# A change to a kernel

A Trainium2 kernel in Tile. Each change is traced through the code before it is run; then its result is given, and at the end why.

## The inputs

From the reference program:

~~~python
D_MODEL = 2048
BATCH = 1
SEQ = 256
DEPTH = 2
D_MIX = D_MODEL
GROUP_W = D_MIX // 4
LRU_W = GROUP_W
LRU_BLOCKS = 8
LRU_BLOCK_W = LRU_W // LRU_BLOCKS
LRU_CONV = 4
LRU_C = 8.0
ATT_HEADS = 8
ATT_KV_HEADS = 2
ATT_GROUP = ATT_HEADS // ATT_KV_HEADS
ATT_HEAD_DIM = GROUP_W // ATT_HEADS
ROPE_AXIS = ATT_HEAD_DIM // 2
ROPE_THETA = 10000.0
Q_BLOCK = 128
GRID_W = 64
HY_W = GROUP_W
HY_CONV = 3
HY_ORDER = 2
HY_BANDS = 8
HY_EMB = 2 * HY_BANDS + 1
HY_FFN = 64
HY_TARGET = 1e-2
HY_FAST_DECAY = 0.3
HY_SLOW_DECAY = 1.5
ML_HEADS = 4
ML_HEAD_DIM = GROUP_W // ML_HEADS
ML_CHUNK = 128
D_FF = -(-8 * D_MODEL // 768) * 256
EPS = 1e-6
IN_SIZES = (LRU_W, LRU_W, ATT_HEADS * ATT_HEAD_DIM, ATT_KV_HEADS * ATT_HEAD_DIM, ATT_KV_HEADS * ATT_HEAD_DIM, 3 * HY_W, GROUP_W, GROUP_W, GROUP_W, GROUP_W, 4 * ML_HEADS)
D_IN = sum(IN_SIZES)
kernel_name = 'hybrid_parallel_group_encoder'
~~~

The reference program's inputs, by name, type and shape:

~~~text
x: float32 [1, 256, 2048]
c: float32 [1, 2048]
w_in: float32 [2, 2048, 5392]
b_in: float32 [2, 5392]
w_out: float32 [2, 2048, 2048]
norm_mix_g: float32 [2, 2048]
norm_ffn_g: float32 [2, 2048]
ada_w: float32 [2, 2048, 12288]
ada_b: float32 [2, 12288]
lru_conv_w: float32 [2, 4, 512]
lru_conv_b: float32 [2, 512]
lru_wa: float32 [2, 2, 8, 64, 64]
lru_ba: float32 [2, 2, 512]
lru_wx: float32 [2, 2, 8, 64, 64]
lru_bx: float32 [2, 2, 512]
lru_lambda: float32 [2, 2, 512]
att_q_norm_g: float32 [2, 64]
att_k_norm_g: float32 [2, 64]
hy_conv_w: float32 [2, 3, 1536]
hy_conv_b: float32 [2, 1536]
hy_w1: float32 [2, 17, 64]
hy_b1: float32 [2, 64]
hy_w2: float32 [2, 64, 64]
hy_b2: float32 [2, 64]
hy_w3: float32 [2, 64, 2048]
hy_sin_freq: float32 [2, 64]
hy_decay: float32 [2, 2048]
hy_skip: float32 [2, 2, 512]
ml_norm_g: float32 [2, 512]
ffn_w1: float32 [2, 2048, 5632]
ffn_w3: float32 [2, 2048, 5632]
ffn_w2: float32 [2, 5632, 2048]
final_g: float32 [2048]
~~~

## The kernel

This version passes the check below. Parts that the changes do not touch are left out, as marked.

~~~python
import math
from contextlib import ExitStack
import numpy as np
import concourse.bacc as bacc
import concourse.bass as bass
import concourse.tile as tile
from concourse import mybir
from concourse.bass_utils import run_bass_kernel_spmd
F32 = mybir.dt.float32
F32R = mybir.dt.float32r
AF = mybir.ActivationFunctionType
ALU = mybir.AluOpType
AX = mybir.AxisListType
PSUM = bass.MemoryType.PSUM
P = 128
DEPTH = 2
D = 2048
T = 256
KT = D // P
DFF = 5632
FB = DFF // P
EPS = 1e-6
PARTS = ((0, 15), (15, 30), (30, 44))
BIG = 1e30
_W = dict(b_in=43, nmix=16, nffn=16, ada_b=96, lcw=16, lcb=4, lba=8, lbx=8, lam=8, qg=1, kg=1,
          hcw=36, hcb=12, skip=8, mlg=4, hb1=1, hb2=1, hsf=1, fin=16)
COL = {}
# ... lines 28 to 31 left out
NPAR = _o
_A_X, _A_G, _B_Q, _B_K, _B_V, _C_U, _D_Q, _D_K, _D_V, _D_O, _GATES = (
    0, 512, 1024, 1536, 1664, 1792, 3328, 3840, 4352, 4864, 5376)
def _in_columns():
    c = np.arange(P)
    blocks = []
    for half in range(2):
        for part in range(3):
            for i in range(2):
                blocks.append(_C_U + part * 512 + (half * 2 + i) * P + c)
    for base in (_D_Q, _D_K, _D_V):
        blocks += [base + i * P + c for i in range(4)]
    for i in range(4):
        blocks.append(np.concatenate([_B_Q + 64 * i + np.arange(64), _B_Q + 64 * (i + 4) + np.arange(64)]))
    blocks += [_B_K + c, _B_V + c]
    blocks += [_A_X + i * P + c for i in range(4)]
# ... lines 48 to 50 left out
IN_BLOCKS = _in_columns()
GATE_ROWS = np.concatenate([np.arange(4), 32 + np.arange(4), 64 + np.arange(4), 96 + np.arange(4)])
GATE_COLS = np.concatenate([_GATES + np.arange(4), _GATES + 8 + np.arange(4),
                            _GATES + 4 + np.arange(4), _GATES + 12 + np.arange(4)])
def _out_rows():
    r = [1024 + np.arange(1024)]
    for i in range(4):
        r += [512 + 64 * i + np.arange(64), 512 + 64 * (i + 4) + np.arange(64)]
    return np.concatenate(r + [np.arange(512)])
OUT_ROWS = _out_rows()
def _constants():
    f = np.float32
    c = {}
    c["ident"] = np.eye(P, dtype=f)
    misc = np.zeros((P, 16), f)
    misc[:, 0] = 1.0
# ... lines 67 to 84 left out
    col = np.tile(np.arange(64, dtype=f), T // 64)
# ... lines 86 to 114 left out
    fwd[:, T] = alt
    dft = np.zeros((P, 5, 512))
    for tt in range(2):
        dft[:, tt] = fwd[tt * P:(tt + 1) * P]
        dft[:, 2, tt * T:(tt + 1) * T] = var[tt * P:(tt + 1) * P].reshape(P, T)
    g = np.zeros((512, T))
    g[:T] = 2.0 * np.cos(w).T / 512.0
# ... lines 122 to 124 left out
    for i in range(2):
        dft[:, 3 + i, :T] = g[i * P:(i + 1) * P]
        dft[:, 3 + i, T:] = g[T + i * P:T + (i + 1) * P]
    c["dft"] = dft.astype(f)
    bands = np.linspace(1e-4, 7, 8, dtype=f)
    ang = (f(2.0 * math.pi) * pos / f(T))[:, None] * bands
# ... lines 131 to 133 left out
def _layout(i):
    a = {k: np.asarray(v) for k, v in i.items()}
    o = {}
    o["xT"] = a["x"][0].T.reshape(KT, P, T).transpose(1, 0, 2)
    o["c"] = a["c"]
    win = a["w_in"]
    sel = win[:, :, IN_BLOCKS.reshape(-1)].reshape(DEPTH, KT, P, 21, 256)
    o["w_in"] = sel.transpose(0, 3, 2, 1, 4)
    gate = np.zeros((DEPTH, D, P), win.dtype)
    gate[:, :, GATE_ROWS] = win[:, :, GATE_COLS]
    o["w_gate"] = gate.reshape(DEPTH, KT, P, P).transpose(0, 2, 1, 3)
    o["w_out"] = a["w_out"][:, OUT_ROWS].reshape(DEPTH, KT, P, 8, 256).transpose(0, 3, 2, 1, 4)
    w13 = np.stack([a["ffn_w1"], a["ffn_w3"]], axis=2).reshape(DEPTH, KT, P, 2, FB, P)
    o["w13"] = w13.transpose(0, 4, 2, 1, 3, 5).reshape(DEPTH, FB, P, KT, 256)
    o["w2"] = a["ffn_w2"].reshape(DEPTH, FB, P, 8, 256).transpose(0, 3, 2, 1, 4)
    o["ada"] = a["ada_w"].transpose(0, 2, 1).reshape(DEPTH, 96, P, D)
    def cols(v):
        return v.reshape(-1, P).T
    par = np.zeros((P, DEPTH, NPAR), np.float32)
    for l in range(DEPTH):
        def put(name, v):
            par[:v.shape[0], l, COL[name]:COL[name] + v.shape[1]] = v
# ... lines 156 to 158 left out
        put("b_in", b.T)
        put("nmix", cols(a["norm_mix_g"][l]))
        put("nffn", cols(a["norm_ffn_g"][l]))
        put("ada_b", cols(a["ada_b"][l]))
        put("lcw", cols(a["lru_conv_w"][l]))
        put("lcb", cols(a["lru_conv_b"][l]))
        put("lba", cols(a["lru_ba"][l]))
        put("lbx", cols(a["lru_bx"][l]))
        put("lam", cols(a["lru_lambda"][l]))
        put("qg", np.tile(a["att_q_norm_g"][l], 2)[:, None])
        put("kg", np.tile(a["att_k_norm_g"][l], 2)[:, None])
        put("hcw", cols(a["hy_conv_w"][l]))
        put("hcb", cols(a["hy_conv_b"][l]))
        put("skip", cols(a["hy_skip"][l]))
        put("mlg", cols(a["ml_norm_g"][l]))
        put("hb1", a["hy_b1"][l][:, None])
        put("hb2", a["hy_b2"][l][:, None])
        put("hsf", a["hy_sin_freq"][l][:, None])
        put("fin", cols(a["final_g"]))
    o["par"] = par
    lg = np.zeros((DEPTH, P, 2, 2, 4, P), np.float32)
    for k, name in enumerate(("lru_wa", "lru_wx")):
        w = a[name]
        for b in range(8):
            h = 64 * (b % 2)
            lg[:, h:h + 64, k, :, b // 2, h:h + 64] = w[:, :, b].transpose(0, 2, 1, 3)
    o["lru_w"] = lg.reshape(DEPTH, P, 16 * P)
    o["hy_w1"] = a["hy_w1"]
    o["hy_w2"] = a["hy_w2"]
    o["hy_w3"] = a["hy_w3"]
    o["hy_decay"] = a["hy_decay"]
    for k, v in _constants().items():
        o["k_" + k] = v
    return {k: np.ascontiguousarray(v) for k, v in o.items()}
LEAD, OUT_LEAD = 3, 5
class Lazy:
    def __init__(self, n, make):
        self.n, self.make, self.made = n, make, []
    def __len__(self):
        return self.n
    def __getitem__(self, k):
        while len(self.made) <= k:
            self.made.append(self.make(len(self.made)))
        return self.made[k]
class Net:
    NRAW, NHL, NADA = 5, 3, 2
    BUFS = dict(h=16, y=16, p=8, s=11, e=5)
    TAGS = dict(h="h", hw="h", dec="h", w3="h", pl="h",
                dft="y", spec="y", sl="y", yc="y", yd="y", yb="y", ya="y", g="y", lr="y", li="y", ad="p",
                p="p",
                he="s", hz="s", vt="s", hn="s", mask="s", gs="s", bs="s", ve="s", ht="s", hd="s",
                rope="s", perm="s", avt="s", aq="s", lw="s", xc="s", lh="s", lb="s",
                hsq="e", hs="e", ta="e", tb="e", me="e", pe="e", pt="e", lt="e")
    def __init__(self, ctx, tc, d):
        self.tc, self.nc, self.d = tc, tc.nc, d
        self.n = 0
        self.last = None
        e = ctx.enter_context
        self.cp = e(tc.tile_pool(name="cp", bufs=1))
        self.wp = e(tc.tile_pool(name="wp", bufs=self.NHL))
        self.sp = e(tc.tile_pool(name="sp", bufs=1))
        self.tp = e(tc.tile_pool(name="tp", bufs=5))
        self.yp = e(tc.tile_pool(name="yp", bufs=12))
        self.pa = e(tc.tile_pool(name="pa", bufs=3, space=PSUM))
        self.pm = e(tc.tile_pool(name="pm", bufs=5, space=PSUM))
        nc = self.nc
        self.par = self.cp.tile([P, DEPTH, NPAR], F32, name="par")
        nc.sync.dma_start(self.par, d["par"])
        self.ident = self.cp.tile([P, P], F32, name="ident")
        nc.sync.dma_start(self.ident, d["k_ident"])
        self.misc = self.cp.tile([P, 16], F32, name="misc")
        nc.sync.dma_start(self.misc, d["k_misc"])
        self.one = self.misc[:, 0:1]
    def nm(self, s):
        self.n += 1
        return f"{s}_{self.n}"
    def slot(self, s, dt=F32):
        tag = self.TAGS[s]
        return self.sp.tile([P, 512], dt, tag=tag, name=self.nm(s), bufs=self.BUFS[tag])
    def tmp(self, s, tag="tmp"):
        return self.tp.tile([P, T], F32, tag=tag, name=self.nm(s))
    def mtmp(self, s):
        return self.tmp(s, "mtmp")
    def tiny(self, n, s="v", tag="tiny"):
        t = self.yp.tile([P, 20], F32, tag=tag, name=self.nm(s))
        return t[:, :n]
    def bank(self, s="m"):
        return self.pm.tile([P, 512], F32, tag="m", name=self.nm(s))
    def pc(self, l, name, i=0, n=1):
        c = COL[name] + i
        return self.par[:, l, c:c + n]
    def load(self, dst, src):
        if self.last is None:
            self.nc.sync.dma_start(dst, src)
        else:
            with self.tc.issue_after(self.last):
                self.nc.sync.dma_start(dst, src)
    def weights(self, items):
        self.items = items
        self.n_dma = self.n_split = self.n_use = 0
        self.raw, self.hl = {}, {}
    def _load(self):
        ap, n = self.items[self.n_dma]
        t = self.wp.tile([P, 1024], F32, tag="raw", name=self.nm("raw"), bufs=self.NRAW)
        self.last = self.nc.sync.dma_start(t[:, :n], ap).ins
        self.raw[self.n_dma] = t
        self.n_dma += 1
    def _split(self):
        k = self.n_split
        n = self.items[k][1]
        t = self.raw.pop(k)
        with self.tc.high_priority(offset=1500):
            hi = self.wp.tile([P, 1024], F32R, tag="hi", name=self.nm("hi"))
            lo = self.wp.tile([P, 1024], F32R, tag="lo", name=self.nm("lo"))
            self.nc.scalar.activation(hi[:, :n], t[:, :n], AF.Copy)
            self.nc.vector.tensor_tensor(lo[:, :n], t[:, :n], hi[:, :n].bitcast(F32), ALU.subtract)
        self.hl[k] = (hi, lo)
        self.n_split += 1
    def next_weights(self):
        k = self.n_use
        while self.n_dma < min(len(self.items), k + self.NRAW):
            self._load()
        while self.n_split < min(len(self.items), k + self.NHL):
            self._split()
        self.n_use += 1
        return self.hl.pop(k)
    def abank(self):
        return self.pa.tile([P, 512], F32, tag="a", name=self.nm("a"))
    def product(self, banks, acts, m):
        mm = self.nc.tensor.matmul
        nk = len(acts)
        per = 8 // m
        for done in range(0, nk, per):
            use = [acts[done + i] for i in range(min(per, nk - done))]
            for ps in banks:
                hi, lo = self.next_weights()
                for i, a in enumerate(use):
                    for b in range(m):
                        o = ps[:, b * T:(b + 1) * T]
                        c = slice((i * m + b) * P, (i * m + b + 1) * P)
                        first = done + i == 0
                        last = done + i == nk - 1
                        mm(o, hi[:, c], a[:, :T], start=first and b == 0, stop=False, skip_group_check=True)
                        mm(o, hi[:, c], a[:, T:], start=False, stop=False, skip_group_check=True)
                        mm(o, lo[:, c], a[:, :T], start=False, stop=last, skip_group_check=True)
    def products(self, n, lead, acts):
        banks = [self.abank() if i < 3 else self.bank("a") for i in range(lead)]
        self.product(banks, acts, 2)
        yield from banks
        for _ in range(n - lead):
            ps = self.abank()
            self.product([ps], acts, 2)
            yield ps
    def split(self, dst, src):
        self.nc.scalar.activation(dst[:, :T], src, AF.Copy)
        self.nc.vector.tensor_tensor(dst[:, T:], src, dst[:, :T].bitcast(F32), ALU.subtract)
    def ada_init(self, order):
        nc = self.nc
        self.cb = self.cp.tile([P, D], F32, name="cb")
        nc.sync.dma_start(self.cb, self.d["c"].to_broadcast([P, D]))
        nc.scalar.activation(self.cb, self.cb, AF.Silu)
        self.mod = [self.cp.tile([P, 96], F32, name=f"mod{l}") for l in range(DEPTH)]
        self.acc = [self.cp.tile([P, 96, 2], F32, name=f"acc{l}") for l in range(DEPTH)]
        self.ada_items = [(l, b, h) for l, b in order for h in range(2)]
        self.ada_at = 0
        self.part = self.cp.tile([P, 32, 2], F32, name="part")
        self.ada_left = 0.0
    def ada(self, n, wide=False):
        nc = self.nc
        self.ada_left += n
        while self.ada_left >= 0.999 and self.ada_at < len(self.ada_items):
            self.ada_left -= 1
            l, b, h = self.ada_items[self.ada_at]
            self.ada_at += 1
            if wide and self.ada_at % 3:
                for q in range(2):
                    c = slice(h * 1024 + q * 512, h * 1024 + q * 512 + 512)
                    t = self.slot("ad")
                    self.load(t, self.d["ada"][l, b, :, c])
                    nc.vector.scalar_tensor_tensor(t, t, 1.0, self.cb[:, c], ALU.mult, ALU.mult,
                                                   accum_out=self.part[:, b, q:q + 1])
                nc.vector.tensor_tensor(self.acc[l][:, b, h:h + 1], self.part[:, b, 0:1], self.part[:, b, 1:2], ALU.add)
                if h == 1:
                    self.ada_sum(l, b)
                continue
            t = self.wp.tile([P, 1024], F32, tag="ada", name=self.nm("ada"), bufs=self.NADA)
            self.load(t, self.d["ada"][l, b, :, h * 1024:(h + 1) * 1024])
            nc.vector.scalar_tensor_tensor(t, t, 1.0, self.cb[:, h * 1024:(h + 1) * 1024], ALU.mult, ALU.mult,
                                           accum_out=self.acc[l][:, b, h:h + 1])
            if h == 1:
                self.ada_sum(l, b)
    def ada_sum(self, l, b):
        self.nc.vector.scalar_tensor_tensor(self.mod[l][:, b:b + 1], self.acc[l][:, b, 0:1], self.acc[l][:, b, 1:2],
                                            self.pc(l, "ada_b", b), ALU.add, ALU.add)
    def modc(self, l, j, k=0, n=1):
        return self.mod[l][:, j * 16 + k:j * 16 + k + n]
    def rsqrt(self, v, n):
        nc = self.nc
        r, a = self.tiny(n, "r"), self.tiny(n, "a")
        nc.scalar.activation(a, v, AF.Sqrt)
        nc.vector.reciprocal(r, a)
        b, c = self.tiny(n, "b"), self.tiny(n, "c")
        nc.vector.tensor_tensor(b, r, r, ALU.mult)
        nc.vector.scalar_tensor_tensor(b, b, -0.5, v, ALU.mult, ALU.mult)
        nc.vector.scalar_tensor_tensor(c, b, 1.5, r, ALU.add, ALU.mult)
        return c
    def square(self, k):
        nc = self.nc
        if k == 0:
            self.sq = self.cp.tile([P, T], F32, tag="sq", name=self.nm("sq"))
            nc.scalar.activation(self.sq, self.x[0], AF.Square)
            self.sqs = [self.sq]
            return
        t = self.tmp("sq")
        nc.scalar.activation(t, self.x[k], AF.Square)
        if k < KT - 2:
            nc.gpsimd.tensor_tensor(self.sq, self.sq, t, ALU.add)
        else:
            self.sqs.append(t)
    def rstd(self):
        nc = self.nc
        ps = self.bank("ss")
        for n, sq in enumerate(self.sqs):
            for tt in range(2):
                nc.tensor.matmul(ps[:, tt:tt + 1], sq[:, tt * P:(tt + 1) * P], self.one, start=n + tt == 0, stop=n == 2,
                                 skip_group_check=True)
        v, r = self.tiny(2), self.tiny(2)
        nc.vector.tensor_scalar(v, ps[:, :2], 1.0 / D, EPS, ALU.mult, ALU.add)
        nc.gpsimd.tensor_tensor(r, v, self.misc[:, 6:8], ALU.pow)
        pb = self.bank("rb")
        for tt in range(2):
            nc.tensor.transpose(pb[:, tt * P:(tt + 1) * P], r[:, tt:tt + 1].to_broadcast([P, P]), self.ident)
        return pb[:, :T]
    def norm(self, l, gname, jsh, jsc):
        nc = self.nc
        rb = self.rstd()
        def make(k):
            if self.first:
                self.ada(4, wide=True)
                self.first = k < KT - 1
            g = self.tiny(1, "g", "tinyn")
            nc.vector.scalar_tensor_tensor(g, self.modc(l, jsc, k), 1.0, self.pc(l, gname, k), ALU.add, ALU.mult)
            t = self.tmp("h")
            nc.vector.scalar_tensor_tensor(t, self.x[k], g, rb, ALU.mult, ALU.mult)
            h = self.slot("h", F32R)
            sh = self.modc(l, jsh, k)
            nc.scalar.activation(h[:, :T], t, AF.Identity, bias=sh)
            nc.vector.scalar_tensor_tensor(h[:, T:], t, sh, h[:, :T].bitcast(F32), ALU.add, ALU.subtract)
            return h
        return Lazy(KT, make)
    def dft(self):
        k = []
        for i in range(5):
            t = self.slot("dft")
            self.load(t, self.d["k_dft"][:, i])
            k.append(t)
        return k
    def sine(self, ps, b, sf):
        nc = self.nc
        z, n = self.mtmp("z"), self.mtmp("n")
        hi = float(np.float32(2 * math.pi))
        lo = float(2 * math.pi - np.float64(np.float32(2 * math.pi)))
        magic = 1.5 * 2.0 ** 23
        q = slice(0, 64)
        nc.vector.tensor_scalar(z[q], ps, b[q], sf[q], ALU.add, ALU.mult)
        nc.vector.tensor_scalar(n[q], z[q], 1.0 / (2 * math.pi), magic, ALU.mult, ALU.add)
        nc.vector.tensor_scalar(n[q], n[q], magic, None, ALU.subtract)
        nc.vector.scalar_tensor_tensor(z[q], n[q], -hi, z[q], ALU.mult, ALU.add)
        nc.vector.scalar_tensor_tensor(z[q], n[q], -lo, z[q], ALU.mult, ALU.add)
        nc.vector.tensor_scalar(z[q], z[q], 3.1415925, -3.1415925, ALU.min, ALU.max)
        h = self.mtmp("sin")
        nc.scalar.activation(h[q], z[q], AF.Sin)
        return h
    def spectra(self):
        nc, d = self.nc, self.d
        ft = self.mtmp("feat")
        nc.sync.dma_start(ft[:17, :], d["k_feat"])
        w, dc, w3 = [], [], {}
        for l in range(DEPTH):
            w.append(self.slot("hw"))
            nc.sync.dma_start(w[l][:17, 0:64], d["hy_w1"][l])
            nc.sync.dma_start(w[l][:64, 64:128], d["hy_w2"][l])
        for l in range(DEPTH):
            dc.append(self.slot("dec"))
            nc.sync.dma_start(dc[l][:4, :], d["hy_decay"][l].rearrange("(q c) -> q c", q=4))
            nc.scalar.activation(dc[l][:4, :], dc[l][:4, :], AF.Abs)
            for q in range(4):
                w3[l, q] = self.slot("w3")
                nc.sync.dma_start(w3[l, q][:64, :], d["hy_w3"][l, :, q * 512:(q + 1) * 512])
        dft = self.dft()
        h = [ft[:17, :]] * DEPTH
        for c, n, b in ((0, 17, "hb1"), (64, 64, "hb2")):
            for l in range(DEPTH):
                ps = self.bank()
                nc.tensor.matmul(ps[:64, :T], w[l][:n, c:c + 64], h[l], start=True, stop=True)
                h[l] = self.sine(ps[:64, :T], self.pc(l, b), self.pc(l, "hsf"))[:64, :]
        self.kept = nc.dram_tensor("spectra", (DEPTH, 2, 2, 3, P, 512), F32, kind="Internal").ap()
        self.rs = [[None, None] for _ in range(DEPTH)]
        for l in range(DEPTH):
            both = [self.spectrum(l, o, dft, h[l], w3, dc[l]) for o in range(2)]
            while both:
                both = [g for g in both if next(g, self) is not self]
    def spectrum(self, l, o, dft, h2, w3, dc):
        nc = self.nc
        hs = {}
        sq = self.slot("hsq")
        for dr in range(2):
            q = o * 2 + dr
            dec = self.bank()
            nc.tensor.matmul(dec, self.ident[:4, q:q + 1].to_broadcast([4, P]), dc[:4, :], start=True, stop=True)
            yield
            for tt in range(2):
                ps = self.bank()
                nc.tensor.matmul(ps, h2[:, tt * P:(tt + 1) * P], w3[l, q][:64, :], start=True, stop=True)
                e = self.slot("he")
                nc.scalar.activation(e, dec, AF.Exp, scale=self.misc[:, 4 + tt:5 + tt])
                nc.vector.tensor_tensor(e, ps, e, ALU.mult)
                hs[dr, tt] = e
                if dr == 0 and tt == 0:
                    nc.scalar.activation(sq, e, AF.Square)
                else:
                    s = self.slot("hs")
                    nc.scalar.activation(s, e, AF.Square)
                    nc.gpsimd.tensor_tensor(sq, sq, s, ALU.add)
                yield
        pl, mi = {}, {}
        for tt in range(2):
            f, b = hs[0, tt], hs[1, tt]
            m, mn = self.misc[:, 3 - 3 * tt:4 - 3 * tt], self.misc[:, 8 + tt:9 + tt]
            pl[tt], mi[tt] = self.slot("pl"), b
            nc.vector.scalar_tensor_tensor(pl[tt], b, m, f, ALU.mult, ALU.add)
            nc.vector.scalar_tensor_tensor(b, b, mn, f, ALU.mult, ALU.add)
            yield
        def tf(cols, src, tiles):
            ps = self.bank()
            for tt in range(2):
                nc.tensor.matmul(ps, cols(tt), src[tt], start=tt == 0, stop=tt == 1)
            for k, c in tiles:
                for hf in range(2):
                    if (k, hf) not in sl:
                        sl[k, hf] = self.slot("sl")
                    nc.scalar.activation(sl[k, hf][:, c * T:(c + 1) * T], ps[:, hf * T:(hf + 1) * T], AF.Copy)
        sl = {}
        tf(lambda tt: dft[tt][:, 0:P], pl, [(0, 0)])
        yield
        tf(lambda tt: dft[2][:, tt * T:tt * T + P], mi, [(0, 1), (1, 0)])
        yield
        tf(lambda tt: dft[2][:, tt * T + P:tt * T + T], pl, [(1, 1)])
        yield
        tf(lambda tt: dft[tt][:, P:2 * P], pl, [(2, 0)])
        yield
        tf(lambda tt: dft[tt][:, 3 * P:4 * P], mi, [(2, 1)])
        for (k, hf), t in sl.items():
            nc.scalar.dma_start(self.kept[l, hf, o, k], t)
        ps = self.bank()
        for ci in range(4):
            nc.tensor.matmul(ps[:, ci:ci + 1], sq[:, ci * P:(ci + 1) * P], self.one, start=True, stop=True)
        v = self.tiny(4)
        nc.vector.tensor_scalar(v, ps[:, :4], EPS, None, ALU.add)
        self.rs[l][o] = self.rsqrt(v, 4)
        yield
    def spectra_of(self, l, hf):
        s = []
        for o in range(2):
            s.append([self.slot("spec") for _ in range(3)])
            for k in range(3):
                self.load(s[o][k], self.kept[l, hf, o, k])
        return s
    def taps(self, src, dst, w, b, left):
        nc = self.nc
        nc.scalar.activation(dst, src, AF.Identity, bias=b, scale=w[left])
        for j, wj in enumerate(w):
            s = left - j
            if s > 0:
                nc.vector.scalar_tensor_tensor(dst[:, s:], src[:, :T - s], wj, dst[:, s:], ALU.mult, ALU.add)
            elif s < 0:
                nc.vector.scalar_tensor_tensor(dst[:, :s], src[:, -s:], wj, dst[:, :s], ALU.mult, ALU.add)
    def hyena(self, l, hf, pv, dft, spec, rs):
        nc = self.nc
        z = []
        for part in range(3):
            dst = self.slot("hz")
            for ci in range(2):
                ch = part * 4 + hf * 2 + ci
                self.taps(pv[part][:, ci * T:(ci + 1) * T], dst[:, ci * T:(ci + 1) * T],
                          [self.pc(l, "hcw", j * 12 + ch) for j in range(3)], self.pc(l, "hcb", ch), 1)
            z.append(dst)
        cur = z[0]
        for o in range(2):
            pt = self.bank()
            for tt in range(2):
                for ci in range(2):
                    nc.tensor.transpose(pt[:, tt * T + ci * P:tt * T + (ci + 1) * P],
                                        cur[:, ci * T + tt * P:ci * T + (tt + 1) * P], self.ident)
            vt = self.slot("vt")
            nc.scalar.activation(vt, pt, AF.Copy)
            ys = []
            for i in range(2):
                pu = self.bank()
                for c, base in ((0, 0), (1, 2)):
                    for tt in range(2):
                        nc.tensor.matmul(pu[:, c * T:(c + 1) * T], dft[tt][:, (base + i) * P:(base + i + 1) * P],
                                         vt[:, tt * T:(tt + 1) * T], start=tt == 0, stop=tt == 1)
                ta, tb = self.slot("ta"), self.slot("tb")
# ... lines 563 to 570 left out
                nc.gpsimd.tensor_tensor(tb[:, :T], tb[:, :T], tb[:, T:], ALU.add)
                ys.append((ta, tb))
            py = self.bank()
            nxt = self.slot("hn")
            for ci in range(2):
                o_ = py[:, ci * T:(ci + 1) * T]
                for i in range(2):
                    for c in range(2):
                        nc.tensor.matmul(o_, ys[i][c][:, ci * P:(ci + 1) * P],
                                         dft[3 + i][:, c * T:(c + 1) * T], start=(i, c) == (0, 0), stop=(i, c) == (1, 1))
                n_ = nxt[:, ci * T:(ci + 1) * T]
                nc.scalar.activation(n_, cur[:, ci * T:(ci + 1) * T], AF.Copy, scale=self.pc(l, "skip", o * 4 + hf * 2 + ci))
# ... lines 583 to 587 left out
        for ci in range(2):
            y = self.slot("yc", F32R)
            self.split(y, cur[:, ci * T:(ci + 1) * T])
            out.append(y)
        return out
    def attention(self, l, pq, pkv):
# ... lines 594 to 600 left out
        for tt in range(2):
            nc.tensor.transpose(pt[:, tt * P:(tt + 1) * P], pkv[:, T + tt * P:T + (tt + 1) * P], self.ident)
        vt = self.slot("avt")
        nc.scalar.activation(vt[:, :T], pt[:, :T], AF.Copy)
        ps = self.bank()
        for i in range(5):
            sq = self.mtmp("asq")
            nc.scalar.activation(sq, src[i], AF.Square)
            for tt in range(2):
                c = tt * 10 + i * 2
                nc.tensor.matmul(ps[:, c:c + 2], sq[:, tt * P:(tt + 1) * P], self.misc[:, 1:3], start=True, stop=True)
        v = self.tiny(20)
        nc.vector.tensor_scalar(v, ps[:, :20], 1.0 / 64, EPS, ALU.mult, ALU.add)
        r = self.rsqrt(v, 20)
        ps = self.bank()
        for tt in range(2):
            nc.tensor.transpose(ps[:10, tt * P:(tt + 1) * P], r[:, tt * 10:tt * 10 + 10], self.ident)
        rt = self.mtmp("rt")
        nc.scalar.activation(rt[:10, :], ps[:10, :T], AF.Copy)
        rot = []
        for i in (4, 0, 1, 2, 3):
            pb = self.bank()
            nc.tensor.matmul(pb[:, :T], perm[(i + 1) // 4][:10, (i + 1) % 4 * P:((i + 1) % 4 + 1) * P], rt[:10, :],
                             start=True, stop=True)
            q, a = self.slot("aq"), self.mtmp("aa")
            nc.vector.scalar_tensor_tensor(q[:, :T], src[i], self.pc(l, "kg" if i == 4 else "qg"), pb[:, :T],
                                           ALU.mult, ALU.mult)
            pr = self.bank()
            nc.tensor.matmul(pr[:, :T], perm[0][:, :P], q[:, :T], start=True, stop=True)
            nc.vector.tensor_tensor(a, pr[:, :T], rope[:, T:], ALU.mult)
            nc.gpsimd.tensor_tensor(q[:, T:], q[:, :T], rope[:, :T], ALU.mult)
            nc.vector.tensor_tensor(q[:, :T], q[:, T:], a, ALU.add)
            rot.append(q)
        k, qs = rot[0], rot[1:]
        out = []
        for i in range(4):
            half = [slice(hh * 64, hh * 64 + 64) for hh in range(2)]
            sc, pe, pT = [], [], []
            for hh in range(2):
                sc.append(self.bank())
                for qt in range(2):
                    nc.tensor.matmul(sc[hh][:, qt * T:(qt + 1) * T], qs[i][half[hh], qt * P:(qt + 1) * P],
                                     k[half[hh], :T], start=True, stop=True)
            for hh in range(2):
                mx, sm = self.tiny(2), self.tiny(2)
                nc.vector.tensor_reduce(mx, sc[hh].rearrange("p (a b) -> p a b", a=2), AX.X, ALU.max)
                nc.vector.tensor_scalar(mx, mx, -0.125, None, ALU.mult)
                pe.append(self.slot("pe"))
                for qt in range(2):
                    c = slice(qt * T, (qt + 1) * T)
# ... lines 651 to 656 left out
            for hh in range(2):
                pb = self.bank()
                for kt in range(2):
                    for qt in range(2):
                        nc.tensor.transpose(pb[:, kt * T + qt * P:kt * T + (qt + 1) * P],
                                            pe[hh][:, qt * T + kt * P:qt * T + (kt + 1) * P], self.ident)
                pT.append(self.slot("pt"))
                nc.scalar.activation(pT[hh], pb, AF.Copy)
            po = self.bank()
            for hh in range(2):
                for kt in range(2):
                    nc.tensor.matmul(po[half[hh], :T], vt[:, kt * P + hh * 64:kt * P + hh * 64 + 64],
                                     pT[hh][:, kt * T:(kt + 1) * T], start=kt == 0, stop=kt == 1)
            y = self.slot("yb", F32R)
            self.split(y, po[:, :T])
            out.append(y)
        return out
    def mlstm(self, l, pq, pk, pv, gates):
# ... lines 675 to 677 left out
        a, lf = self.mtmp("ga"), self.mtmp("lf")
        nc.scalar.activation(a, gates, AF.Abs)
        nc.scalar.activation(a, a, AF.Exp, scale=-1.0)
        nc.scalar.activation(a, a, AF.Ln, bias=1.0)
        nc.vector.scalar_tensor_tensor(lf, gates, 0.0, a, ALU.min, ALU.subtract)
        ps = self.bank()
# ... lines 684 to 699 left out
        ps = self.bank()
        for tt in range(2):
# ... lines 702 to 707 left out
        for tt in range(2):
# ... lines 709 to 720 left out
        for hp in range(2):
# ... lines 722 to 747 left out
            for tt in range(2):
# ... lines 749 to 769 left out
                for j in range(2):
# ... lines 771 to 776 left out
                    nc.scalar.activation(s[:, :P], o, AF.Square, accum_out=ss[:, k:k + 1])
        v = self.tiny(8)
        nc.vector.tensor_scalar(v, ss, 1.0 / P, EPS, ALU.mult, ALU.add)
        r = self.rsqrt(v, 8)
        out = []
        for hp in range(2):
            pb = self.bank()
            for tt in range(2):
                for j in range(2):
                    o = ht[tt, hp][:, j * P:(j + 1) * P]
                    k = tt * 4 + hp * 2 + j
                    nc.vector.tensor_scalar(o, o, r[:, k:k + 1], None, ALU.mult)
                    nc.tensor.transpose(pb[:, j * T + tt * P:j * T + (tt + 1) * P], o, self.ident)
            hn = self.slot("hd")
            for j in range(2):
                nc.scalar.activation(hn[:, j * T:(j + 1) * T], pb[:, j * T:(j + 1) * T], AF.Copy,
                                     scale=self.pc(l, "mlg", hp * 2 + j))
            out.append(hn)
        return out
    def softplus(self):
        nc = self.nc
        lam = self.cp.tile([P, DEPTH, 8], F32, name="lam")
        x, z, z2, s = (self.cp.tile([P, DEPTH, 8], F32, name=n) for n in ("sx", "sz", "sz2", "ss"))
        for l in range(DEPTH):
            nc.vector.tensor_copy(lam[:, l], self.pc(l, "lam", 0, 8))
        nc.scalar.activation(x, lam, AF.Abs)
        nc.scalar.activation(x, x, AF.Exp, scale=-1.0)
        nc.vector.tensor_scalar(z, x, 2.0, None, ALU.add)
        nc.vector.reciprocal(z, z)
        nc.vector.tensor_tensor(z, z, x, ALU.mult)
        nc.vector.tensor_tensor(z2, z, z, ALU.mult)
        nc.vector.tensor_scalar(s, z2, 2.0 / 17, 2.0 / 15, ALU.mult, ALU.add)
        for k in range(13, 0, -2):
            nc.vector.tensor_tensor(s, s, z2, ALU.mult)
            nc.vector.tensor_scalar(s, s, 2.0 / k, None, ALU.add)
        nc.vector.tensor_tensor(s, s, z, ALU.mult)
        nc.vector.tensor_scalar(lam, lam, -1.0, 0.0, ALU.mult, ALU.max)
        nc.vector.tensor_tensor(s, s, lam, ALU.add)
        self.sp4 = self.cp.tile([P, DEPTH, 8], F32, name="sp4")
        self.sp8 = self.cp.tile([P, DEPTH, 8], F32, name="sp8")
        nc.vector.tensor_scalar(self.sp4, s, 4.0, None, ALU.mult)
        nc.vector.tensor_scalar(self.sp8, s, -8.0, None, ALU.mult)
    def rglru(self, l, px):
# ... lines 820 to 824 left out
        for i in range(2):
            t = self.slot("xc")
            for j in range(2):
                k = i * 2 + j
                self.taps(px[i][:, j * T:(j + 1) * T], t[:, j * T:(j + 1) * T],
                          [self.pc(l, "lcw", q * 4 + k) for q in range(4)], self.pc(l, "lcb", k), 2)
            xc.append(t)
        it = [(dr, i, j) for dr in range(2) for i in range(2) for j in range(2)]
        r, gi, th = ({(dr, i): self.slot(n) for dr in range(2) for i in range(2)} for n in ("lr", "li", "lt"))
        def cut(j):
            return slice(j * T, (j + 1) * T)
        for dr in range(2):
            for i in range(2):
                for g, t, bn in ((0, r, "lba"), (1, gi, "lbx")):
                    ps = self.bank()
                    for j in range(2):
                        k = i * 2 + j
                        nc.tensor.matmul(ps[:, cut(j)], wg[g * 2 + dr][:, k * P:(k + 1) * P], xc[i][:, cut(j)],
                                         start=True, stop=True)
                        nc.scalar.activation(t[dr, i][:, cut(j)], ps[:, cut(j)], AF.Sigmoid,
                                             bias=self.pc(l, bn, dr * 4 + k))
# ... lines 846 to 869 left out
    def gated(self, h, g, s):
        out = []
        for i in range(2):
            self.nc.vector.tensor_tensor(h[i], h[i], g[i], ALU.mult)
            for j in range(2):
                y = self.slot(s, F32R)
                self.split(y, h[i][:, j * T:(j + 1) * T])
                out.append(y)
        return out
    def proj(self, l, h, blk, func=AF.Identity, scale=False):
        nc = self.nc
        ps = next(self.banks)
        o = self.slot("p")
        for b in range(2):
# ... lines 884 to 887 left out
            else:
                nc.scalar.activation(o[:, c], ps[:, c], func, bias=self.pc(l, "b_in", blk + b))
        self.ada(self.rate)
        return o
    def mixer(self, l, h):
        nc = self.nc
        yc = []
        self.banks = self.products(21, LEAD, h)
        dft = None
        for hf in range(2):
            pv = [self.proj(l, h, hf * 6 + i * 2) for i in range(3)]
            dft = dft or self.dft()
            spec = self.spectra_of(l, hf)
            yc += self.hyena(l, hf, pv, dft, spec, self.rs[l])
        dq = [self.proj(l, h, 12 + i * 2, scale=True) for i in range(2)]
        dk = [self.proj(l, h, 16 + i * 2) for i in range(2)]
        dv = [self.proj(l, h, 20 + i * 2) for i in range(2)]
        ps = self.abank()
# ... lines 906 to 919 left out
    def add_to_stream(self, l, acts, jg, squares, lead):
        for j, ps in enumerate(self.products(8, lead, acts)):
            for b in range(2):
                k = j * 2 + b
                self.nc.vector.scalar_tensor_tensor(self.x[k], ps[:, b * T:(b + 1) * T], self.modc(l, jg, k),
                                                    self.x[k], ALU.mult, ALU.add)
                if squares:
                    self.square(k)
            self.ada(self.rate)
    def ffn(self, l, h):
        nc = self.nc
        for p, (k0, k1) in enumerate(PARTS):
            gs = []
            for ps in self.products(k1 - k0, 1 if p else LEAD, h):
# ... lines 934 to 937 left out
                self.split(g, s)
                gs.append(g)
                self.ada(32 / 14 if p == 0 else self.rate)
            self.add_to_stream(l, gs, 5, p == len(PARTS) - 1, 1)
    def weight_items(self):
        d, it = self.d, []
        def put(aps, k0, k1, w=256):
            per = 1024 // w
            for k in range(k0, k1, per):
                n = min(per, k1 - k)
                it.extend((ap[:, k:k + n, :].rearrange("p a b -> p (a b)"), n * w) for ap in aps)
        def pairs(aps, lead, k0=0, k1=KT):
            put(aps[:lead], k0, k1)
            for ap in aps[lead:]:
                put([ap], k0, k1)
        for l in range(DEPTH):
            w = [d["w_in"][l, j] for j in range(21)]
            pairs(w[:12], LEAD)
            put([d["w_gate"][l]], 0, KT, P)
            pairs(w[12:], 1)
            pairs([d["w_out"][l, j] for j in range(8)], OUT_LEAD)
            for p, (k0, k1) in enumerate(PARTS):
                pairs([d["w13"][l, j] for j in range(k0, k1)], 1 if p else LEAD)
                pairs([d["w2"][l, j] for j in range(8)], 1, k0, k1)
        return it
    def run(self, out):
        nc, d = self.nc, self.d
        xs = self.cp.tile([P, KT, T], F32, name="x")
        self.x = [xs[:, k] for k in range(KT)]
        for q in range(4):
            nc.sync.dma_start(xs[:, q * 4:q * 4 + 4], d["xT"][:, q * 4:q * 4 + 4])
        for k in range(KT):
            self.square(k)
        order = [(0, j * 16 + k) for k in range(16) for j in (1, 0)]
        order += [(0, j * 16 + k) for j in (2, 4, 3, 5) for k in range(16)]
        order += [(1, j * 16 + k) for j in (1, 0, 2, 4, 3, 5) for k in range(16)]
        self.ada_init(order)
        self.first = True
        h = self.norm(0, "nmix", 0, 1)
        self.spectra()
        self.weights(self.weight_items())
        self.bqs = self.cp.tile([P, DEPTH, 4], F32, name="bqs")
        nc.vector.tensor_scalar(self.bqs, self.par[:, :, COL["b_in"] + 12:COL["b_in"] + 16], P ** -0.5, None, ALU.mult)
        self.softplus()
        rates = ((96 / 29, 64 / 50), (96 / 29, 0.0))
        for l in range(DEPTH):
            h = h or self.norm(l, "nmix", 0, 1)
            self.rate = rates[l][0]
            y = self.mixer(l, h)
            self.add_to_stream(l, y, 2, True, OUT_LEAD)
            h = self.norm(l, "nffn", 3, 4)
            self.rate = rates[l][1]
            self.ffn(l, h)
            h = None
        rb = self.rstd()
        for q in range(4):
            t = self.wp.tile([P, 4, T], F32, tag="raw", name=self.nm("o"), bufs=self.NRAW)
            for i in range(4):
                k = q * 4 + i
                nc.vector.scalar_tensor_tensor(t[:, i], self.x[k], self.pc(0, "fin", k), rb, ALU.mult, ALU.mult)
            nc.sync.dma_start(out[:, q * 4:q * 4 + 4], t)
def kernel(**inputs):
    arrays = _layout(inputs)
    nc = bacc.Bacc("TRN2", target_bir_lowering=False, num_devices=1)
    d = {k: nc.dram_tensor("in_" + k, v.shape, F32, kind="ExternalInput").ap() for k, v in arrays.items()}
    out = nc.dram_tensor("out_0", (P, KT, T), F32, kind="ExternalOutput").ap()
    with tile.TileContext(nc) as tc, ExitStack() as ctx:
        Net(ctx, tc, d).run(out)
    r = run_bass_kernel_spmd(nc, [{"in_" + k: v for k, v in arrays.items()}], core_ids=[0])
    return np.ascontiguousarray(r.results[0]["out_0"].transpose(2, 1, 0)).reshape(1, T, D)
~~~

## The check

Each version is built for the chip and then run in the instruction-level simulator with its race detector on. The run must end, and the outputs must be finite and agree with the reference within bounds. A version can fail by a data race, a semaphore race, a deadlock, NaN or inf, wrong values, a read of memory that it has not written, or a refusal by the build. The simulator fills memory that was never written with NaN and refuses most reads of bytes that still belong to an earlier tile. Tile gives a tile its slot at its first write; tiles of one tag take their slots in the order in which the code first writes them, while other ready work may be reordered; a deadlock over slots is found when the kernel is built. The race detector takes semaphore waits and drains, with what follows from them, as order. Queue order serves between TensorE's matmuls and transposes, except in the row-tile case below; on another engine it does not order a compute instruction's write after an earlier compute instruction's read, whatever the distance. It also counts as data races, when nothing orders them, two engines on one PSUM bank and 32-partition quadrant, reads included; two matmuls from different row tiles of one tiling mode into one bank and quadrant; and two Pool instructions in which different Q7 cores both read or both write the same 16 partitions, the cores being counted from each operand's start partition. A wait on an engine's compute instruction covers its earlier compute instructions. Most reads of SBUF or PSUM bytes last written under another tensor's name are refused, padding included.

## Change 1, to the kernel above

~~~diff
--- before.py
+++ after.py
@@ -191,6 +191,7 @@
         o["k_" + k] = v
     return {k: np.ascontiguousarray(v) for k, v in o.items()}
 LEAD, OUT_LEAD = 3, 5
+PRE = 8
 class Lazy:
     def __init__(self, n, make):
         self.n, self.make, self.made = n, make, []
@@ -274,12 +275,15 @@
             self.nc.vector.tensor_tensor(lo[:, :n], t[:, :n], hi[:, :n].bitcast(F32), ALU.subtract)
         self.hl[k] = (hi, lo)
         self.n_split += 1
-    def next_weights(self):
+    def fetch(self):
         k = self.n_use
         while self.n_dma < min(len(self.items), k + self.NRAW):
             self._load()
         while self.n_split < min(len(self.items), k + self.NHL):
             self._split()
+    def next_weights(self):
+        k = self.n_use
+        self.fetch()
         self.n_use += 1
         return self.hl.pop(k)
     def abank(self):
@@ -393,9 +397,8 @@
         nc = self.nc
         rb = self.rstd()
         def make(k):
-            if self.first:
-                self.ada(4, wide=True)
-                self.first = k < KT - 1
+            while self.ada_at < 4 * k + 4 and not l and jsh == 0:
+                self.ada(1, wide=True)
             g = self.tiny(1, "g", "tinyn")
             nc.vector.scalar_tensor_tensor(g, self.modc(l, jsc, k), 1.0, self.pc(l, gname, k), ALU.add, ALU.mult)
             t = self.tmp("h")
@@ -458,6 +461,14 @@
             both = [self.spectrum(l, o, dft, h[l], w3, dc[l]) for o in range(2)]
             while both:
                 both = [g for g in both if next(g, self) is not self]
+                self.early(2.2)
+    def early(self, n):
+        self.ada(min(n, 64 - self.ada_at), wide=True)
+        k = min(self.ada_at // 4, KT)
+        if k:
+            self.h0[k - 1]
+        if k >= PRE and not self.n_dma:
+            self.fetch()
     def spectrum(self, l, o, dft, h2, w3, dc):
         nc = self.nc
         hs = {}
@@ -972,10 +983,10 @@
         order += [(0, j * 16 + k) for j in (2, 4, 3, 5) for k in range(16)]
         order += [(1, j * 16 + k) for j in (1, 0, 2, 4, 3, 5) for k in range(16)]
         self.ada_init(order)
-        self.first = True
-        h = self.norm(0, "nmix", 0, 1)
+        self.weights(self.weight_items())
+        self.h0 = h = self.norm(0, "nmix", 0, 1)
+        self.early(8)
         self.spectra()
-        self.weights(self.weight_items())
         self.bqs = self.cp.tile([P, DEPTH, 4], F32, name="bqs")
         nc.vector.tensor_scalar(self.bqs, self.par[:, :, COL["b_in"] + 12:COL["b_in"] + 16], P ** -0.5, None, ALU.mult)
         self.softplus()
~~~

### Trace

1. The hunks in order.
- `PRE = 8`: a new constant.
- `fetch` is split out of `next_weights`; same loops; tags raw (5 slots), hi and lo (3 each).
- `make(k)`: the ada calls now run while `ada_at < 4*k+4`, for l=0 and jsh=0 only; tags p ("ad", 8 slots), ada (2 slots), `part`, `acc`, `mod`.
- `spectra`: `self.early(2.2)` after each round; `early` makes ada items, makes h0 tiles (tag h, 16 slots) and calls `fetch` once.
- `run`: `weights` moves up, `early(8)` stands before `spectra`.

2. Does `fetch` alter `next_weights`? It runs the same two loops with k = `n_use`. The early call has n_use=0: five loads into raw, three splits into hi and lo. The splits free raw 0 to 2 and need only their own DMA. The first `next_weights` then finds n_dma=5 and n_split=3 and pops `hl[0]`. One side effect: `self.last` is now set during the spectra, so later `load` calls are queued on the sync queue behind the fifth raw DMA, which needs a free raw slot only, and raw has five.

3. The trips of `early`. Each `spectrum` generator yields 2×(1+2)=6 times, then 2, then 4 between the tf calls, then 1 at the end: 13 yields, and a 14th round ends it. So 14 calls for each layer, 28 in all.
- `early(8)`: ada_at=8, k=2, h0[0] and h0[1] are made; in `make(1)` the test 8<8 is false.
- After round n, ada_at = 8+floor(2.2n) (the threshold 0.999 absorbs rounding): n=1 gives 10, n=2 gives 12 (h0[2]), n=11 gives 32 (k=8, fetch), n=14 gives 38 (k=9), n=22 gives 56 (k=14), n=24 gives 60 (k=15), n=25 gives 63.
- n=26: min(2.2, 1)=1, ada_left about 1.0, ada_at=64, k=16. n=27 and 28 add 0 and the remainder is near 0. No item 64 or later is taken wide, so `part[:, b]` keeps b<32.

4. Is `mod[0]` written before `make(k)` reads it? The order gives items 4k..4k+3 to blocks 16+k and k, each with h=0,1; `ada_sum` writes the column at h==1. `h0[k-1]` is made only when ada_at ≥ 4k, which covers `modc(0,1,k-1)` and `modc(0,0,k-1)`. For the later norms the condition `not l and jsh == 0` is false, as `first` was false before; ada_at is 64 on entry to the mixer as it effectively was, so the rates give the same totals.

5. Tag h has 16 slots and is shared: `TAGS` maps h, hw, dec, w3 and pl to it. In the passing code the h0 tiles were made lazily in the mixer, after the spectra. Now they are written among the spectra tiles, and each is held until the mixer's `product` calls read it (`acts[done + i]`, for all 21 banks). Order of first writes and last readers:
- h0[0], h0[1]: held to the mixer. Count 2.
- hw ×2: freed after the two small matmul stages.
- dec ×2 and w3 ×8: dc[l] is read by the `dec` matmuls, w3[l,q] by the `ps` matmuls of layer l. Written in the order hw0, hw1, dc0, four w3, dc1, four w3: count 2+12=14, fits. After hw is freed: 12.
- Layer 0 rounds 1 to 6: ada_at=21 at n=6, k=5, three more h tiles: 15. In round 1 to 6 the w3[0,q] are read: q=0,2 in rounds 2,3 and q=1,3 in rounds 5,6; dc0 last in round 4. After round 6 five are freed: 10.
- Rounds 7, 8: four pl, h0[5] at n=8 (ada_at 25; n=7 gives 23): 15 at most. pl is last read by the fourth tf, which runs in round 12 (tf1 in round 9, tf2 in 10, tf3 in 11, tf4 in 12).
- n=10 gives 30, k=7; n=11 gives 32, k=8. n=9 gives 27, k=6. At n=10: 7 h + 5 (dc1, w3 of layer 1) + 4 pl = 16. At n=11 h0[7] needs a 17th slot. It waits for a pl to be freed by round 12, written later in the code.

6. Does that wait close a cycle? Round 12 needs PSUM banks of tag m, an sl tile already allotted or new (tag y), and the engines. Other ready work may be reordered, so the tf4 matmuls do not have to stand behind `make(7)`. sl tiles (2,0),(2,1) for both o: y holds 5 dft + 12 sl = 17 against 16, as in the passing code; the diff adds nothing to y. The "h" temp uses tag tmp, the spectra use mtmp, e and s. "ad" uses p only. tiny: `tinyn` is separate from `tiny`. So round 12 can run and frees pl; this first overflow resolves.

7. Layer 1. At n=14: 9 h + 5 = 14. Rounds n=15 to 20: ada_at = 41, 43, 45, 47, 49, 52, so k = 10, 10, 11, 11, 12, 13. Frees: w3[1,0], w3[1,2] after n=17, dc1 after n=18, the last two after n=20. Counts: n=15: 15; n=17: 11+3=14; n=19: 12+2; n=20: 13+0. Fits.
- n=21 (round 7): two pl[0]: 15; ada_at=54, k=13.
- n=22 (round 8): o=0 pl[1]: 16. o=1 pl[1]: the 17th tile. 13 h + 4 pl = 17.

8. Can the 17th be served? It waits for a release. pl[0], pl[1] of o=0 are read by tf1, tf3, tf4 of o=0, written later in the code. Does o=0 proceed without o=1? Its tf1 takes `self.bank()`, tag m. The m tiles are first written in code order: tf1(o0), tf1(o1), tf2(o0), tf2(o1), tf3(o0), and so on. In tf1(o1) the bank is first written by the matmul tt=0, which reads pl[0] of o=1, available. So that bank is first written and stays held, since tt=1 lacks pl[1]. tf2(o0) and tf2(o1): `mi[1]` of o=1 is the in-place `b` update; it must follow the read of `b` by the blocked pl[1] write. tf2(o1) tt=0 writes its bank and holds it. tf3(o1) likewise would hold one.

9. Banks: pm has 5, and `pb` from `rstd` is tag m; `rb` is read by every `make(k)` up to k=15, which are blocked on tag h behind pl. So `rb` holds one, leaving 4. Held: tf1(o1), tf2(o1), tf3(o1) = 3, one left for the o=0 stages in turn, so tf4(o0) could get a bank, provided earlier o=0 banks drain.

10. The drain needs sl tiles, tag y, first written in code order: round 9 writes sl(0,0),(0,1) of o=0, then those of o=1, whose first write reads the tf1(o1) bank after both matmuls, and is blocked. tf2(o0) first writes sl(1,hf), which come after those in tag y: blocked, and its bank is held. Held banks: rb, tf1(o1), tf2(o0), tf2(o1), tf3(o0) (it writes sl(1,·), not yet allotted) = 5. tf3(o1) and tf4(o0) get no bank. pl of o=0 and pl[0] of o=1 are never freed; the 13 h tiles are freed only after the mixer reads all 16.

11. The cycle: pl[1](o1) waits for an h slot; that needs tf4(o0); that needs an m bank; the banks need sl tiles ordered behind tf1(o1), which reads pl[1](o1). It rests on printed lines and on the write order per tag, so it holds on every schedule. The mixer's middle part is left out and does not enter. No race or unwritten read was found, and the slot deadlock should be met at the build, before any run.

Verdict before the run: it deadlocks (chance of passing: 6 in 100).

### Result

The version deadlocked.

~~~text
DeadlockException: Deadlock detected!
Tile hi_384_1492 (needed by I-1494, InstActivation from kernel.py::274) is waiting for a slot of tag 'hi' of pool 'wp' (bufs=3); all of that tag's slots are held by hi_375_1402, hi_378_1432, hi_381_1462.
Tile pl_292_959 (needed by I-960, InstTensorScalarPtr from kernel.py::500) is waiting for a slot of tag 'h' of pool 'sp' (bufs=16); all of that tag's slots are held by h_109_405, h_132_473, h_146_518, h_169_587, h_178_619, h_218_738, h_234_784, h_253_841, h_271_894, h_285_936, h_37_210, h_40_217, h_91_352, pl_286_939, pl_287_942, pl_291_956.
Tile raw_441_1758 (needed by I-1759, InstDMACopy from kernel.py::264) is waiting for a slot of tag 'raw' of pool 'wp' (bufs=5); all of that tag's slots are held by raw_377_1430, raw_380_1460, raw_383_1490, raw_386_1520, raw_438_1728.
Tile m_328_1073 (needed by I-1074, InstMatmult from kernel.py::506) is waiting for a slot of tag 'm' of pool 'pm' (bufs=5); all of that tag's slots are held by m_303_991, m_309_1009, m_312_1018, m_321_1045, m_322_1050.
If the tiles on a line above must be live at the same time, raise bufs= for their tag or give some of them another tag.
  line 1015, in kernel: with tile.TileContext(nc) as tc, ExitStack() as ctx:
~~~

## Trying a fix

Steps 7, 8 and 11 found it: `pl_292_959` is the 17th tile of tag 'h', behind thirteen h tiles and `pl_286_939`, `pl_287_942`, `pl_291_956`; the five banks before `m_328_1073` follow. `early` must leave four slots for layer 1's `pl`, so at most `KT - 4` h tiles.

~~~diff
--- before.py
+++ after.py
@@ -465,5 +465,5 @@
     def early(self, n):
         self.ada(min(n, 64 - self.ada_at), wide=True)
-        k = min(self.ada_at // 4, KT)
+        k = min(self.ada_at // 4, KT - 4)
         if k:
             self.h0[k - 1]
~~~

With twelve early h tiles, layer 1 holds 12 + 4 = 16, so all four `pl` tiles get slots and both transforms can proceed. The last four h tiles come lazily in the mixer, after their ada items. `h0[7]` still waits once for a layer 0 `pl`, a wait the failed build evidently passed. The count has no spare slot, and a race or wrong value could still show in the first run, but the dependencies are all tracked. Chance of passing: 87 in 100.

The patched version passed the check.

The run confirms that a cap of `KT - 4` lets the build finish and the check pass; the patched version was not run on a chip. It cures the fault for the check: twelve `h` and four `pl` tiles fit the 16 slots. It gives up making the last four `h0` tiles among the spectra. Another tag for `pl` in `TAGS`, with its slots recounted, is another place to mend.

## Why change 1 failed

Tiles of one tag get their slots in the order in which the code first writes them, and a slot comes free only after its tile's last use. `TAGS` puts `h` and `pl` in one tag. The early `h0` tiles are read last in the mixer, and the `pl` tiles by the fourth `tf`, which stands behind the blocked write through the banks and the `sl` order. Before the change, `Lazy` made the `h` tiles only in the mixer, after the last `pl`.

On a chip. The build stops while the instructions are being ordered, so no program exists and nothing reaches a chip.

The trace in hindsight. Step 7 decided it, with its count of 13 h + 4 pl = 17 against 16. The cycle of step 11 stands.

Step 9 is false: "`rb` holds one, leaving 4". `make(k)` reads `rb` into `t`, tag tmp with 5 slots, before it writes the h tile, so the three remaining reads can run. The message lists five `m_` holders and no `rb`.

Step 10 is false in "Held banks: rb, …" and "tf3(o1) and tf4(o0) get no bank": tf3(o1) holds the fifth bank, and the first to wait is tf4(o0).

Step 6 is false in "y holds 5 dft + 12 sl = 17 against 16": `spectrum` reads only `dft[0]` to `dft[2]`, and the mixer loads its own, so `dft[3]` and `dft[4]` are released once loaded and y needs 3 + 12 = 15. Its conclusion does not suffer: the 13 allotted `h` tiles show that the layer 0 overflow resolved. The patched version keeps that overflow and passes.

To carry over. When a change makes long-lived tiles earlier, count the live tiles of their tag round by round against `bufs`, with every name that `TAGS` maps to it. At each overflow follow the release through the other tags in write order, and test which instruction really holds each slot.
